# A change to a kernel

A Trainium2 kernel in raw Bass. Each change is traced through the code before it is run; then its result is given, and at the end why.

## The inputs

From the reference program:

~~~python
D_MODEL = 1024
BATCH = 1
SEQ = 512
DEPTH = 2
N_A = DEPTH // 2
N_B = DEPTH - N_A
H_A = 4
DK_A = D_MODEL // H_A
DV_A = 2 * DK_A
WIDTH_A = H_A * DV_A
CHUNK = 128
ROPE_BASE_A = 10000.0
H_B = 16
QK_NOPE = 128
QK_ROPE = 64
V_HEAD = 128
Q_LORA = 768
KV_LORA = 512
WIDTH_B = H_B * V_HEAD
Q_BLOCK = 128
ROPE_BASE_B = 10000.0
IN_A = H_A * DK_A * 2 + WIDTH_A + WIDTH_A
IN_B = Q_LORA + WIDTH_B
DEEPNORM_ALPHA = (2.0 * DEPTH) ** 0.25
DEEPNORM_BETA = (8.0 * DEPTH) ** -0.25
DEPTH_2 = 1
MIX_WIDTH = D_MODEL
POOL_WIDTH = MIX_WIDTH // 2
POOL_WINDOWS = (2, 4, 8, 16)
N_POOL_GROUPS = len(POOL_WINDOWS)
POOL_GROUP = POOL_WIDTH // N_POOL_GROUPS
NA_WIDTH = MIX_WIDTH - POOL_WIDTH
NA_HEAD_DIM = 64
NA_HEADS = NA_WIDTH // NA_HEAD_DIM
GRID_W = 64
WIN_ROWS = 8
WIN_COLS = 16
COL_BLOCK = 16
COL_BAND = 2 * WIN_COLS
N_COL_BLOCKS = GRID_W // COL_BLOCK
D_FF = 4 * D_MODEL
IN_WIDTH = POOL_WIDTH + 3 * NA_WIDTH
EPS = 1e-6
_drawn_inputs = setup_inputs
def setup_inputs(seed=0):
    out = dict(first_inputs(seed))
    for name, value in second_inputs(seed + 1).items():
        if name != "x":
            out[name + "_2"] = value
    return out
def setup_inputs(seed=0):
    import zlib
    import numpy as np
    out = dict(_drawn_inputs(seed))
    spreads = {}
    factors = {'b_q_norm': 8.0,
     'kv_norm': 8.0,
     'norm_mix_g_2': 4.723,
     'norm_mlp_g_2': 3.364,
     'final_g_2': 2.868}
    for name, (base, spread) in spreads.items():
        noise = np.random.default_rng([zlib.crc32(name.encode()), seed]).standard_normal(out[name].shape)
        drawn = base * np.exp(spread * noise) if base else spread * noise
        out[name] = __import__('jax').numpy.asarray(drawn.astype(out[name].dtype))
    for name, factor in factors.items():
        out[name] = (out[name] * factor).astype(out[name].dtype)
    return out
~~~

## The kernel

This version passes the check below. Parts that the changes do not touch are left out, as marked.

~~~python
from collections import namedtuple
from contextlib import ExitStack
import numpy as np
import concourse.bass as bass
from concourse import mybir
F32 = mybir.dt.float32
F32R = mybir.dt.float32r
BF16 = mybir.dt.bfloat16
ALU = mybir.AluOpType
ACT = mybir.ActivationFunctionType
AX = mybir.AxisListType.X
P = 128
SEQ = 512
DM = 1024
TT = SEQ // P
KX = DM // P
# ... lines 17 to 19 left out
MASKED = -1e30
HA, DKA, DVA = 4, 256, 512
# ... lines 22 to 25 left out
PAIRS = HB // 2
SCALE_B = float(NOPE + ROPE) ** -0.5
# ... lines 28 to 31 left out
BLK = 16
# ... lines 33 to 35 left out
BAND_START = [min(max(j * BLK - 8, 0), GRID - BAND) for j in range(NBLK)]
# ... lines 37 to 43 left out
PANEL = 2304
PAN = 2048
# ... lines 46 to 50 left out
L0 = M0 + 3 * PAIRS
WO = L0 + 8
UP = WO + 4
END = UP + 16
# ... lines 55 to 64 left out
AO = Seven(2, 0, 0, END, 0, (8, 8, 8, 8), ((0, 1), (2, 3), (4, 5), (6, 7), (0, 1), (2, 3), (6, 7)))
BO = Seven(2, 14, 14, END + 8, 8, (36, 36, 36, 36), ((2, 3), (4, 5), (6, 7), (0, 1), (2, 3), (4, 5), (6, 7)))
# ... lines 67 to 69 left out
GATHERS, COPIES = 16, 4
# ... lines 71 to 78 left out
SPLITS = 9
# ... lines 80 to 86 left out
MORE = 2 * (SPLITS * HA - B0)
# ... lines 88 to 106 left out
def program(nc, t, out):
    with ExitStack() as ctx:
# ... lines 109 to 115 left out
        bank = [ctx.enter_context(nc.psum_tensor(f"bank{i}", [P, 512], F32)) for i in range(8)]
        stage = [sb(f"stage{i}", [P, PANEL]) for i in range(2)]
# ... lines 118 to 264 left out
        w_hi = sem("w_hi")
        w_lo = sem("w_lo")
# ... lines 267 to 277 left out
        xt_t = sem("xt_t")
        xt_hi = sem("xt_hi")
        xt_lo = sem("xt_lo")
        y_done = sem("y_done")
# ... lines 282 to 396 left out
        d_sum = sem("d_sum")
# ... lines 398 to 400 left out
        d_ev = sem("d_ev")
# ... lines 402 to 461 left out
        up_r1, up_s3, up_s2, up_s4 = (hid[:, 16 + 2 * k:18 + 2 * k, :].rearrange("p t (a n) -> p (t a) n", a=2)
# ... lines 463 to 481 left out
        def parts(p):
            if p in APART:
                return whi_a, wlo_a
            i = (p + sum(p > b for b in APART)) % 2
            return whi[i], wlo[i]
# ... lines 487 to 509 left out
        def _(sp):
            def load(p, width=PAN, n=0):
                if p >= 2:
                    sp.wait_ge(w_lo, 2 * n + 2 * (p - 1))
# ... lines 514 to 517 left out
            for c, r in enumerate(FIRST_W):
                sp.dma_start(stage[0][:, r], t["w"][0, :, r]).then_inc(first[c] if c < 4 else a_ld[0], 16)
# ... lines 520 to 547 left out
            def seven_load(st, d):
                f, g = divmod(d, st.dq)
                if d >= 3:
                    sp.wait_ge(d_tlo, 2 * (st.at + d - 2))
                if g == 0 and SUMMED[f] is not None:
                    sp.wait_ge(t_sum, 16 * st.ready[SUMMED[f]])
                sp.dma_start(seven_stage(st, d)[:, 0:PAN], seven_panel(st, f, g)).then_inc(d_ld[(st.at + d) % 3], 16)
# ... lines 555 to 562 left out
            for p in range(B0, M0 - 1):
                if p < B0 + 2:
                    sp.wait_ge(d_tlo, 2 * (AO.at + 13 + p - B0))
# ... lines 566 to 580 left out
            sp.wait_ge(w_lo, 2 * (L0 - 1))
            seven_load(BO, 0)
            store(PAIRS - 2)
            sp.wait_ge(w_lo, 2 * L0)
# ... lines 585 to 598 left out
            for p in range(L0, L0 + 6):
                if p < L0 + 2:
                    sp.wait_ge(d_tlo, 2 * (BO.at + 13 + p - L0))
# ... lines 602 to 621 left out
            def up_load(n):
# ... lines 623 to 626 left out
                elif n < 3:
                    sp.wait_ge(w_lo, 2 * (WO + 2 + n))
# ... lines 629 to 640 left out
            for d in range(7 * DN.dq):
                if d < 3:
                    sp.wait_ge(d_tlo, 2 * (DN.at + d - 2))
# ... lines 644 to 651 left out
        def _(pool):
            def split_lo(p, width=PAN, n=0):
                for s in range(2):
                    pool.wait_ge(w_hi, 2 * n + (MORE + 2 * p + s + 1))
                    r = slice(s * width // 2, (s + 1) * width // 2)
                    hi, lo = parts(p)
                    pool.tensor_tensor(lo[:, r], stage[p % 2][:, r], hi[:, r].bitcast(F32), ALU.subtract
                                       ).then_inc(w_lo, 1)
# ... lines 660 to 664 left out
            def sum_step(st, i, copies, base):
# ... lines 666 to 668 left out
                elif k == 1:
                    add_to_sum(st, 2, g, block_panel(st, 3, g), copies[0], 0)
                elif k == 2:
# ... lines 672 to 678 left out
            def weights_lo(st, d):
                hi, lo = seven_parts(st, d)
                for b in range(2):
                    r = slice(b * PAN // 2, (b + 1) * PAN // 2)
                    pool.wait_ge(d_thi, 2 * (st.at + d) + b + 1)
# ... lines 684 to 696 left out
            for c, r in enumerate(FIRST_W):
                pool.wait_ge(f_hi, c + 1)
                pool.tensor_tensor(wlo[0][:, r], stage[0][:, r], whi[0][:, r].bitcast(F32), ALU.subtract
# ... lines 700 to 703 left out
            for h in range(HA):
                for j in BY_POOL:
                    if h and j != A_B22:
                        head_lo(h, j)
                    if j in (A_B22, A_B11):
                        for i in SUMS_AT.get((h, j), ()):
                            if i < 4:
                                sum_step(AO, i, (4, 8), 0)
                            else:
                                add_to_sum(AO, 1 if i < 6 else 3, i % 2, sum_panel(AO, 0 if i < 6 else 1, i % 2), 8,
                                           4 if i < 6 else 6)
            pool.wait_ge(g_plo, 10 * HA)
            pool.sem_inc(w_lo, 2 * B0 - 10 * HA)
            weights_lo(AO, 0)
            pool.wait_ge(t_sum, 16 * 8)
            pool.wait_ge(w_lo, 2 * (B0 + 1))
# ... lines 720 to 724 left out
            for m in range(3 * PAIRS):
# ... lines 726 to 728 left out
                elif m == 3:
                    up_sum(1, 3)
                if 3 <= m < 11:
                    sum_step(BO, m - 3, (28, 28), 16)
# ... lines 733 to 740 stand in the diff
                pool.wait_ge(w_hi, MORE + 2 * p + s // 2 + 1)
                last = pool.tensor_tensor(lo[:, r], stage[p % 2][:, r], hi[:, r].bitcast(F32), ALU.subtract)
                if s % 2:
                    last.then_inc(w_lo, 1)
# ... lines 745 to 752 left out
            for m in range(12):
                if m == 0:
                    band_lo(1)
                if m in (2, 3):
                    quarter(L0 + 6, 2 * (m - 2))
                    quarter(L0 + 6, 2 * (m - 2) + 1)
                if m == 5:
                    band_lo(2)
                if m in (6, 7):
                    quarter(L0 + 7, 2 * (m - 6))
                    quarter(L0 + 7, 2 * (m - 6) + 1)
# ... lines 764 to 780 left out
        def _(pe):
            def panel(p, nk):
                return [w[:, 0:PANEL // nk * nk if nk == KQ else PAN].rearrange("p (k n) -> p k n", k=nk)
                        for w in parts(p)]
            def need(p, n, nk, k):
                if k in (0, nk // 2):
                    pe.wait_ge(w_lo, 2 * n + (2 * p + 1 + (k > 0)))
            def tiles(p, n, nk, parts, moving, lo, hi, before, signal, ready=None):
                wh, wl = panel(p, nk)
                for m in range(lo, hi):
                    before(m)
                    for k in range(nk):
# ... lines 793 to 795 left out
                        if ready:
                            pe.wait_ge(ready[0], k + 1)
                            pe.matmul(parts[m][:, :], wh[:, k, c], moving[0][:, k, :], start=k == 0, stop=False)
                            pe.matmul(parts[m][:, :], wl[:, k, c], moving[0][:, k, :], start=False, stop=False)
                            pe.wait_ge(ready[1], k + 1)
                            last = pe.matmul(parts[m][:, :], wh[:, k, c], moving[1][:, k, :], start=False,
                                             stop=k == nk - 1)
                            continue
                        last = split_dots(pe, parts[m][:, :], wh[:, k, c], wl[:, k, c],
                                          moving[0][:, k, :], moving[1][:, k, :], k == 0, k == nk - 1)
                    last.then_inc(signal, 1)
            def token_tiles(p, n, nk, k0, dst, start, stop, before, signal):
                wh, wl = panel(p, nk)
# ... lines 809 to 829 left out
            def first_product(src, ready, count, round_, p, signal, turned):
                def half(c, q, k0=0, k1=4):
                    wh, wl = panel(p + c, 4)
                    pe.wait_ge(xt_lo, KX * round_ + 2 * q + c + 1)
# ... lines 834 to 859 left out
            def seven(st, d, blocks, dst=None, c0=0, c1=512, start=False):
# ... lines 861 to 864 left out
                for kk in range(PK):
                    if kk % 2 == 0:
                        pe.wait_ge(d_tlo, 2 * (st.at + d) + kk // 2 + 1)
# ... lines 868 to 874 left out
            def seven_free(n, f, last):
# ... lines 876 to 879 left out
                elif f == 6:
                    pe.wait_ge(d_ev, GATHERS * n + last)
# ... lines 882 to 974 left out
            for k in range(KX):
# ... lines 976 to 978 left out
                pe.wait_ge(xt_hi, k + 1)
# ... lines 980 to 984 left out
                pe.wait_ge(xt_lo, k + 1)
# ... lines 986 to 995 left out
            for d in range(13):
# ... lines 997 to 1007 left out
                seven(AO, d, (0, 1)).then_inc(d_pe, 1)
            seven(AO, 13, (0,)).then_inc(d_end, 1)
            turn_x(xres, n_x, 0, 0)
            seven(AO, 13, (1,)).then_inc(d_pe, 1)
# ... lines 1012 to 1020 left out
            for q in range(TT):
                pe.wait_ge(b_clo, q + 1)
                r = slice(q * P, (q + 1) * P)
                for k in range(KX):
                    if q == 0 and k in (0, 3):
                        pe.wait_ge(w_lo, 2 * (M0 - 1) + 1 + (k > 0))
# ... lines 1027 to 1047 left out
            with pe.Fori(0, PAIRS // 2) as it:
                for s in range(2):
# ... lines 1050 to 1089 left out
                    def turn(e, i):
# ... lines 1091 to 1094 left out
                        at = (q - kt) * P + (256 if kt == 3 else 0)
# ... lines 1096 to 1137 left out
            for d in range(13):
# ... lines 1139 to 1145 left out
                seven(BO, d, (0, 1)).then_inc(d_pe, 1)
            seven(BO, 13, (0,)).then_inc(d_end, 1)
            turn_x(h_tok, r_h, 0, 0)
            seven(BO, 13, (1,)).then_inc(d_pe, 1)
# ... lines 1150 to 1205 left out
            def pairs(i):
# ... lines 1207 to 1209 left out
                elif i == 0:
# ... lines 1211 to 1224 left out
            def turns(m):
                if m >= 2:
                    pe.wait_ge(e_tlo, m - 1)
                elif m == 0:
# ... lines 1229 to 1252 left out
            tiles(L0 + 2, 0, KX, O[0:], (xhi, xlo), 0, 2, nothing, l_u)
# ... lines 1254 to 1298 left out
            for q, j in LAST:
                if q == 3:
                    turn_x(h2_tok, r_h, TT, j)
                for b, kk, c in products(q, j):
# ... lines 1303 to 1306 left out
                    if j == 1 and kk == 1:
                        last.then_inc(y_done, 1)
                if (q, j) == (3, 0):
                    last.then_inc(half_done, 1)
            def up_product(i, f):
# ... lines 1312 to 1318 stand in the diff
                for kk in range(PK):
                    c = slice(512 * c0 + kk * P, 512 * c0 + (kk + 1) * P)
                    last = split_dots(pe, bank[4 * (i % 2) + b][:, half * HALF:(half + 1) * HALF], wh[:, c], wl[:, c],
                                      x_hi[:, kk, :], x_lo[:, kk, :], kk == 0, kk == PK - 1)
                return last
            turn_x(h2_tok, r_h, TT, 2)
            pe.wait_ge(xt_hi, 3 * KX + 8)
            for i in range(UPN):
# ... lines 1327 to 1336 stand in the diff
                    last = up_product(i, f)
                    if f == 5 or k == 6:
                        last.then_inc(u_m, 2 if f == 5 and k == 6 else 1)
            for d in range(7 * DN.dq - 2):
# ... lines 1341 to 1343 left out
                elif g == 0 and f >= 4:
# ... lines 1345 to 1351 left out
            pe.wait_ge(d_ev, GATHERS * 2 + 16)
            seven(DN, d + 1, (1,), bank[0][:, 0:256], 256, 512, True).then_inc(d_end, 1)
        @block.scalar
        def _(act):
            def split_hi(p, used=None, count=0, width=PAN, n=0):
# ... lines 1357 to 1359 left out
                for s in range(2):
                    r = slice(s * width // 2, (s + 1) * width // 2)
                    act.activation(parts(p)[0][:, r], stage[p % 2][:, r], ACT.Copy).then_inc(w_hi, 1)
            def copy(dst, src, signal, scale=1.0):
                act.activation(dst, src, ACT.Copy, scale=scale).then_inc(signal, 1)
            def operand_hi(st, d):
# ... lines 1366 to 1368 left out
                if SUM_OF[f] is not None:
                    act.wait_ge(d_sum, st.sums + (2 * UPN + 8 if st is DN else 0) + st.dq * SUM_OF[f] + g + 1)
                copy(operand_parts(st, d)[0], operand(st, d), d_shi)
            def weights_hi(st, d):
                act.wait_ge(d_ld[(st.at + d) % 3], loads(st.at + d))
# ... lines 1374 to 1382 left out
            def up_hi(n, halves=(0, 1)):
                act.wait_ge(d_ld[(UA + n) % 3], loads(UA + n))
                act.wait_ge(d_sum, 19 if n == 2 else up_sums(n // 2) + n % 2 + 1)
                if n >= 3:
                    act.wait_ge(u_m, n - 2)
                for b in halves:
                    r = up_halves(n)[b]
                    copy(up_set(n)[1][:, r], up_set(n)[0][:, r], d_thi)
# ... lines 1391 to 1398 left out
            def copy_step(h, k):
                if k == 0 and h:
                    act.wait_ge(t_copy, 16 * (4 * h + 1))
                if h < 2:
                    i, g = (0, 2, 1, 3)[2 * h + k // 2], k % 2
                    act.dma_start(sum_panel(AO, i, g), block_panel(AO, (0, 3, 2, 1)[i], g)).then_inc(t_copy, 16)
                elif h == 2:
# ... lines 1406 to 1412 left out
            def norms(y0, ln=None, rms=None, squares_to=None, scratch=None, round_=None, next_panel=None, free=None, done=0,
                      free1=None):
                def deviation(q):
                    act.wait_ge(n_mu, TT * ln + q + 1)
                    act.activation(scratch[:, q % 2, :], xres[:, q, :], ACT.Square, bias=small[:, 0, q:q + 1],
                                   accum_out=small[:, 3, q:q + 1]).then_inc(n_ss, 1)
                    act.wait_ge(n_ss, TT * ln + q + 1)
                    act.activation(small[:, 1, q:q + 1], small[:, 3, q:q + 1], ACT.Sqrt, scale=1.0 / DM,
                                   bias=eps[:, 0:1]).then_inc(n_sd, 1)
                def root_mean_square(q):
# ... lines 1423 to 1426 left out
                    act.activation(small[:, 1, 4 + q:5 + q], small[:, 3, 4 + q:5 + q], ACT.Sqrt, scale=1.0 / DM,
                                   bias=eps[:, 1:2]).then_inc(r_sd, 1)
                def transposed(q, columns=(0, 1)):
                    for c in columns:
                        act.wait_ge(xt_t, KX * (round_ - 1) + 2 * q + c + 1)
                        copy(xhi[:, 4 * c:4 * c + 4, q * P:(q + 1) * P],
                             bank[2 * q + c][:, :].rearrange("p (k n) -> p k n", k=4), xt_hi)
                        if round_ == 3:
# ... lines 1435 to 1443 stand in the diff
                    act.wait_ge(d_sum, 19 + sums)
                    copy(up_operand(f)[0], src, xt_hi)
                if ln is None:
                    root_mean_square(0)
                    root_mean_square(1)
                    transposed(0, (0,))
                    root_mean_square(2)
# ... lines 1451 to 1468 stand in the diff
                    deviation(1)
                    split_hi(next_panel, free, done - 1)
                    transposed(0)
# ... lines 1472 to 1477 left out
                else:
                    deviation(0)
                    root_mean_square(0)
                    deviation(1)
                    split_hi(next_panel, free, done - 1)
# ... lines 1483 to 1490 stand in the diff
                    root_mean_square(3)
                    transposed(3)
            xt_view = xres[:, :, :].rearrange("p t (a n) -> p (t a) n", a=2)
            for c, x in enumerate(FIRST_X[0:3]):
                act.dma_start(xt_view[:, x, :], t["xT"][:, x, :]).then_inc(xt_ld[c], 16)
            for c, r in enumerate(FIRST_W):
                act.wait_ge(first[c] if c < 4 else a_ld[0], 16)
                copy(whi[0][:, r], stage[0][:, r], f_hi)
                act.wait_ge(xt_ld[c], 16)
                for k in range(FIRST_X[c].start, FIRST_X[c].stop):
                    copy(xhi[:, k, :], xt_view[:, k, :], xt_hi)
# ... lines 1502 to 1516 left out
            def head(h):
# ... lines 1518 to 1553 left out
                if h == HA - 1:
                    act.wait_ge(a_ot, 4 * h)
                    operand_hi(AO, 0)
                    operand_hi(AO, 1)
# ... lines 1558 to 1561 left out
                def tanh(q):
# ... lines 1563 to 1566 left out
                    act.activation(W[q % 2][:, :], gate[:, q, :], ACT.Tanh, scale=0.5).then_inc(a_th, 1)
                if h + 1 < HA:
                    head_hi(h + 1, AQ, (a_ld[0], 32 * h + 48), (a_m, 7 * h + 6))
                else:
                    act.wait_ge(a_m, 7 * h + 6)
                    weights_hi(AO, 0)
# ... lines 1573 to 1580 left out
                else:
                    act.wait_ge(a_m, 7 * HA)
                    weights_hi(AO, 1)
                    operand_hi(AO, 2)
                    weights_hi(AO, 2)
# ... lines 1586 to 1597 left out
            act.dma_start(rows[:, :, :], t["ln"][0]).then_inc(aux["rows"], 16)
# ... lines 1599 to 1642 left out
            def pairs(it, last=False):
                for s in range(2):
# ... lines 1645 to 1670 left out
                    def exps(e):
                        for i, q in enumerate(Q_ORDER):
                            w = (q + 1) * P
                            at = q * (q + 1) // 2 * P
# ... lines 1675 to 1682 left out
                    def tanh(m):
                        act.wait_ge(m_g, c(2, m + 3))
                        act.wait_ge(m_st[m], 32 * it + (16 * s + 16))
                        act.activation(gt[:, m, :], bank[0][:, :], ACT.Tanh, scale=0.5).then_inc(m_th, 1)
# ... lines 1687 to 1711 left out
            for d in range(2, 14):
# ... lines 1713 to 1716 left out
                if d == 7:
                    act.wait_ge(m_og, 2 * PAIRS + 2)
                    act.dma_start(rows2[:, :, :], t["ln"][1]).then_inc(aux["rows2"], 16)
                    act.dma_start(grow[:, :], t["grow"][0]).then_inc(aux["grow"], 16)
            act.activation(eps[:, 3:4], eps[:, 1:2], ACT.Sqrt)
            norms(TT, ln=1, rms=0, squares_to=h_tok, scratch=mixT[:, 0:4, :].rearrange("p (t a) n -> p t (a n)", a=2),
                  round_=2, next_panel=L0, free=d_pe, free1=d_pe, done=BO.at + 13)
# ... lines 1724 to 1789 left out
            def row_hi(p, s):
# ... lines 1791 to 1796 left out
                act.activation(parts(p)[0][:, r], stage[p % 2][:, r], ACT.Copy).then_inc(w_hi, 1)
# ... lines 1798 to 1812 left out
            for i in range(NS + 3):
                if i < NS:
# ... lines 1815 to 1817 left out
                    for e in range(2):
                        act.activation(nt[:, i % 3, e, :], bank[4 + i % 2][:, e * 256:(e + 1) * 256], ACT.Exp,
                                       scale=-1.0, bias=nsm[:, i % 3, 0, e:e + 1],
# ... lines 1821 to 1885 left out
            def hidden(i):
                act.wait_ge(u_r, i + 1)
                for h in range(2):
                    act.activation(hid[:, UPN * h + i, :], eight[:, 2 * h:2 * h + 2, :].rearrange("p a n -> p (a n)"),
                                   ACT.Relu, scale=1.0 - 2 * h).then_inc(u_s, 1)
# ... lines 1891 to 1893 left out
            for i in range(1, UPN):
# ... lines 1895 to 1900 left out
                up_hi(2 * i + 1)
# ... lines 1902 to 1905 left out
            for d in range(7 * DN.dq):
# ... lines 1907 to 1909 left out
                elif f == 4:
# ... lines 1911 to 1915 left out
                elif d == 2:
                    hidden(UPN - 1)
            squares = hid[:, 0:2 * TT, :].rearrange("p (t a) n -> p t (a n)", a=2)
            def scale_of(q, count):
# ... lines 1920 to 1923 left out
                act.activation(small[:, 1, 4 + q:5 + q], small[:, 3, 4 + q:5 + q], ACT.Sqrt, scale=1.0 / DM,
# ... lines 1925 to 1931 left out
            act.wait_ge(d_ev, GATHERS * 2 + 12)
# ... lines 1933 to 1940 left out
            act.activation(small[:, 1, 0:1], small[:, 3, 2:3], ACT.Sqrt, scale=1.0 / DM,
# ... lines 1942 to 1947 left out
        def _(dve):
            own = Own(dve, dv)
            def lo_of(dst, src, hi, signal):
                dve.tensor_tensor(dst, src, hi.bitcast(F32), ALU.subtract).then_inc(signal, 1)
            def lo_scaled(dst, src, scale, hi, signal):
                dve.scalar_tensor_tensor(out=dst, in0=src, scalar=scale, in1=hi.bitcast(F32), op0=ALU.mult,
                                         op1=ALU.subtract).then_inc(signal, 1)
            def combine(st, d):
# ... lines 1956 to 1961 left out
                elif f == 2:
                    ins = dve.tensor_tensor(a21, a22, a21, ALU.subtract)
                elif f == 3:
                    ins = dve.tensor_tensor(x, x, a22, ALU.add)
                elif f == 5:
# ... lines 1967 to 1969 left out
                ins.then_inc(d_sum, 1)
            def operand_lo(st, d):
                hi, lo = operand_parts(st, d)
                dve.wait_ge(d_shi, st.op + d + 1)
                lo_of(lo, operand(st, d), hi, d_slo)
            def weights_lo(st, d):
                dve.wait_ge(d_tlo, 2 * (st.at + d))
                hi, lo = seven_parts(st, d)
                for b in range(2):
                    r = slice(b * PAN // 2, (b + 1) * PAN // 2)
                    dve.wait_ge(d_thi, 2 * (st.at + d) + b + 1)
                    lo_of(lo[:, r], seven_stage(st, d)[:, r], hi[:, r], d_tlo)
            def remainders(st, d):
                operand_lo(st, d)
                for b in range(2):
                    r = slice(b * PAN // 2, (b + 1) * PAN // 2)
                    dve.wait_ge(d_thi, 2 * (st.at + d) + b + 1)
                    lo_of(seven_parts(st, d)[1][:, r], seven_stage(st, d)[:, r], seven_parts(st, d)[0][:, r], d_tlo)
                    if b == 0 and d + 1 < 7 * st.dq:
                        combine(st, d + 1)
            def gathers(st, n, d):
                wide = st is DN
                dq, x, y = st.dq, kept(st)[:, 0], kept(st)[:, 1]
                def onto(q, c, src, op, first=False, last=False):
# ... lines 1994 to 1996 left out
                    elif last:
# ... lines 1998 to 2002 left out
                    ins.then_inc(d_ev, 1)
                def done(f):
                    dve.wait_ge(d_pe, st.op + dq * (f + 1))
# ... lines 2006 to 2012 stand in the diff
                        onto(2 + a, 1, product(2, a), SUB, first=True)
                if d == at[1]:
                    for a in range(2):
                        onto(a, 1, product(2, a), SUB, first=True)
                if d == at[2]:
                    done(3)
                    dve.wait_ge(d_x, COPIES * n + 4)
                    for a in range(2):
                        dve.tensor_tensor(x[:, a, :], x[:, a, :], product(3, a), SUB).then_inc(d_ev, 1)
                if d == at[3]:
                    dve.wait_ge(d_ev, GATHERS * n + 6)
                    for a in range(2):
                        onto(a, 1, x[:, a, :], SUB)
                if d == at[4]:
                    for a in range(2):
                        dve.tensor_tensor(y[:, a, :], y[:, a, :], x[:, a, :], ADD).then_inc(d_ev, 1)
                if d == at[5]:
                    dve.wait_ge(d_ev, GATHERS * n + 10)
                    for a in range(2):
                        onto(2 + a, 1, y[:, a, :], SUB, last=True)
                if d == at[6]:
                    done(4)
                    onto(0, 0, product(4, 0), ADD, first=True, last=True)
                if d == at[7]:
                    for a in range(2):
                        onto(2 + a, 0, y[:, a, :], ADD, first=True)
                if d == at[8]:
                    onto(1, 0, product(4, 1), ADD, first=True, last=True)
            def up_t2(i):
                dve.wait_ge(d_ld[(UA + 2 * i) % 3], loads(UA + 2 * i))
                x = up_set(2 * i)[0]
                dve.tensor_tensor(x[:, 1536:2048], x[:, 0:512], x[:, 512:1024], ADD).then_inc(d_sum, 1)
            def up_t4(i):
                if i == 0:
                    dve.wait_ge(w_lo, 2 * (WO + 3))
                dve.wait_ge(d_sum, up_sums(i) + 1)
                x, y = up_set(2 * i)[0], up_set(2 * i + 1)[0]
                dve.tensor_tensor(y[:, 1024:1536], x[:, 1536:2048], x[:, 1024:1536], ADD).then_inc(d_sum, 1)
            def up_lo(n, halves=(0, 1)):
                for b in halves:
                    r = up_halves(n)[b]
                    dve.wait_ge(d_thi, 2 * (UA + n) + b + 1)
# ... lines 2055 to 2069 stand in the diff
                            if c == 0:
                                own.mark(dve.tensor_tensor(xres[:, q, w], xres[:, q, w], y, ALU.add))
                            else:
                                own.settle()
                                dve.tensor_tensor(xres[:, q, w], xres[:, q, w], y, ALU.add).then_inc(n_x, 1)
# ... lines 2075 to 2081 stand in the diff
                        dve.wait_ge(d_end, ln + 1)
                    elif q == 3:
                        dve.wait_ge(d_pe, st.op + 14)
                    w = slice(c * 512, (c + 1) * 512)
                    own.mark(dve.scalar_tensor_tensor(out=xres[:, q, w], in0=xres[:, q, w], scalar=1.0,
                                                      in1=bank[st.banks[f][q % 2]][:, :], op0=ALU.mult,
                                                      op1=SUB if f == 5 else ADD, accum_out=mv[:, q, c:c + 1]))
                    own.settle()
                    dve.tensor_scalar(small[:, 0, q:q + 1], mv[:, q, 0:1], mv[:, q, 1:2], -1.0 / DM, ALU.add,
                                      ALU.mult).then_inc(n_mu, 1)
                def centre(q):
                    dve.wait_ge(n_mu, TT * ln + q + 1)
# ... lines 2094 to 2096 left out
                def shift(q):
                    dve.wait_ge(n_sd, TT * ln + q + 1)
# ... lines 2099 to 2101 left out
                                             in1=gb[:, 1, :], op0=ALU.mult, op1=ALU.add).then_inc(n_x, 1)
                def scale(q):
                    dve.wait_ge(r_sd, TT * rms + q + 1)
                    own.mark(dve.reciprocal(small[:, 2, 4 + q:5 + q], small[:, 1, 4 + q:5 + q]))
# ... lines 2106 to 2114 stand in the diff
                def second_lo(q):
                    dve.wait_ge(xt_hi, 3 * KX + (9, 11)[q - 2])
                    lo_of(xlo[:, 4:8, q * P:(q + 1) * P], bank[2 * q + 1][:, :].rearrange("p (k n) -> p k n", k=4),
                          xhi[:, 4:8, q * P:(q + 1) * P], xt_lo)
                def sum_lo(f, src, count):
                    dve.wait_ge(xt_hi, 3 * KX + count)
                    hi, lo = up_operand(f)
                    lo_of(lo, src, hi, xt_lo)
                def block_sum(dst, q, a, b, op, done=0):
                    dve.wait_ge(xt_t, 2 * KX + 2 * q + 2)
                    if done:
                        dve.wait_ge(d_sum, 19 + done)
                    dve.tensor_tensor(dst[:, :, (q - 2) * P:(q - 1) * P], a, b, op).then_inc(d_sum, 1)
# ... lines 2128 to 2139 stand in the diff
                    gather(1)
                    scale(0)
                    scale(1)
                    gather(2)
# ... lines 2144 to 2159 stand in the diff
                    dve.wait_ge(d_sum, 19 + 6)
                    dve.tensor_tensor(up_s4, up_s2, up_x[:, 4:8, :], SUB).then_inc(d_sum, 2)
                    sum_lo(1, up_s3, 15)
# ... lines 2163 to 2165 left out
                elif rms is None:
                    gather(0)
                    centre(0)
                    shift(0)
# ... lines 2170 to 2180 stand in the diff
                    shift(3)
                    transposed(2)
                    transposed(3)
                else:
                    gather(0)
                    centre(0)
# ... lines 2187 to 2202 stand in the diff
                    centre(3)
                    shift(3)
                    transposed(2)
                    scale(3)
# ... lines 2207 to 2216 left out
            for k in range(KX):
                dve.wait_ge(xt_hi, k + 1)
                lo_of(xlo[:, k, :], xt_view[:, k, :], xhi[:, k, :], xt_lo)
# ... lines 2220 to 2235 left out
            def rope_lo(h, a):
                for m in range(2):
                    dve.wait_ge(a_qkhi, 4 * h + (2 * a + m + 1))
                    lo_of(qk_lo[:, 2 * a + m, :], work[:, 2 * m, :], qk_hi[:, 2 * a + m, :], a_qklo)
            def head_lo(h, j, b):
# ... lines 2241 to 2243 left out
                lo_of(lo[:, r], a_staged(h, j)[:, r], hi[:, r], g_dlo)
            def operand_sum(i):
                s1, s3, s2, s4 = [x.rearrange("p t (a n) -> p (t a) n", a=2) for x in (
# ... lines 2247 to 2250 left out
                to, x, y, op = ((s1, a21, a22, ALU.add), (s2, s1, a11, ALU.subtract), (s3, a11, a21, ALU.subtract),
                                (s4, a12, s2, ALU.subtract))[i - 1]
                dve.tensor_tensor(to, x, y, op).then_inc(vs_s, 1)
            def operand_sum_lo(n):
# ... lines 2255 to 2258 left out
                lo_of(to[:, 1], src.rearrange("p t (a n) -> p (t a) n", a=2), to[:, 0], vs_l)
# ... lines 2260 to 2264 left out
            def head(h):
                s0, s1, s2 = a_stage[2], a_stage[1], a_stage[0]
# ... lines 2267 to 2270 left out
                def v_low(q, src):
                    dve.wait_ge(a_vhi, 4 * h + q + 1)
                    lo_of(v_lo[:, q, :], src, v_hi[:, q, :], a_vlo)
# ... lines 2274 to 2277 left out
                def t3():
                    dve.wait_ge(a_ld[0], 32 * h + 32)
                    dve.tensor_tensor(s1, s2, s1, ALU.subtract).then_inc(g_sum, 1)
                def scores_lo():
                    for i, kt in enumerate(S_ORDER):
                        w = SEQ - kt * P
                        dve.wait_ge(a_shi, 4 * h + i + 1)
                        lo_of(s_lo[:, KT_AT[kt]:KT_AT[kt] + w], work[:, kt, 0:w],
                              s_hi[:, KT_AT[kt]:KT_AT[kt] + w], a_slo)
                def plain_lo(j):
                    dve.wait_ge(g_plo, 10 * h + 2 * BY_POOL[j])
                    hi, lo = a_parts(h, j)
                    for b in range(2):
                        r = slice(b * PAN // 2, (b + 1) * PAN // 2)
                        dve.wait_ge(g_hi, 2 * (SPLITS * h + j) + b + 1)
                        lo_of(lo[:, r], a_staged(h, j)[:, r], hi[:, r], g_plo)
# ... lines 2294 to 2328 left out
                dve.tensor_tensor(s0, s2, s0, ALU.subtract).then_inc(g_sum, 1)
# ... lines 2330 to 2344 left out
                if h == HA - 1:
                    operand_lo(AO, 0)
                    operand_lo(AO, 1)
# ... lines 2348 to 2377 left out
                if h == HA - 1:
                    combine(AO, 2)
                    weights_lo(AO, 1)
# ... lines 2381 to 2397 left out
            dve.wait_ge(d_slo, AO.at + 2)
            dve.wait_ge(d_tlo, 2 * (AO.at + 2))
            for d in range(2, 13):
                if d == 4:
                    dve.wait_ge(a_ot, 4 * HA)
                    dve.wait_ge(aux["x"], 16)
                gathers(AO, 0, d)
# ... lines 2405 to 2411 stand in the diff
            lo_of(wkr_lo[:, :], wkr[:, :], wkr_hi[:, :], b_wl)
            dve.wait_ge(b_css, TT)
            dve.tensor_scalar(small[:, 0, 0:TT], small[:, 3, 0:TT], 1.0 / KVLORA, RMS_EPS, ALU.mult, ALU.add
# ... lines 2415 to 2451 left out
            for e in range(2):
                f, other = (slice(ROPE * x, ROPE * x + ROPE) for x in (e, 1 - e))
                lo_of(kr_lo[f, e, :], rtmp[f, 0, :], kr_hi[f, :], b_krlo)
                dve.memset(kr_lo[other, e, :].bitcast(F32), 0.0).then_inc(b_krlo, 1)
            dve.wait_ge(b_krlo, 4)
            def pairs(it, last=False):
                for s in range(2):
# ... lines 2459 to 2463 left out
                    lo_of(qn_lo[:, 0, :], bank[4][:, :], qn_hi[:, 0, :], m_qlo)
                    for e in range(2):
                        f, other = (slice(ROPE * x, ROPE * x + ROPE) for x in (e, 1 - e))
                        dve.wait_ge(m_qhi, c(4, e + 2))
                        lo_of(qr[other, e, :], rtmp[f, 0, :], qr[f, e, :], m_qlo)
                    dve.wait_ge(m_qhi, c(4, 4))
                    lo_of(qn_lo[:, 1, :], bank[5][:, :], qn_hi[:, 1, :], m_qlo)
                    for m in range(2):
                        dve.wait_ge(m_kvhi, c(4, m + 1))
                        lo_of(kn_lo[:, m, :], bank[m][:, :], kn_hi[:, m, :], m_kvlo)
                    for m in range(2):
                        dve.wait_ge(m_kvhi, c(4, m + 3))
                        lo_of(vb_lo[:, 2 * m:2 * m + 2, :].rearrange("p t n -> p (t n)"), bank[2 + m][:, :],
                              vb_hi[:, 2 * m:2 * m + 2, :].rearrange("p t n -> p (t n)"), m_kvlo)
                    def softmax(e):
                        for i, q in enumerate(Q_ORDER):
# ... lines 2480 to 2487 left out
                            dve.tensor_tensor_reduce(bank[4 + q][:, 0:w], bank[4 + q][:, 0:w], added,
                                                     scale=-SCALE_B, scalar=-MASKED, op0=ALU.add, op1=ALU.min,
                                                     accum_out=sm[:, 1, x:x + 1]).then_inc(m_nb, 1)
                        for i, q in enumerate(Q_ORDER):
                            x = 4 * e + q
                            at, w = q * (q + 1) // 2 * P, (q + 1) * P
# ... lines 2494 to 2496 left out
                            dve.tensor_scalar(prob[:, at:at + w], prob[:, at:at + w], sm[:, 3, x:x + 1], 0.5,
                                              ALU.mult, ALU.mult).then_inc(m_p, 1)
                    def turned(e, b):
                        r = slice((0, 512, 896)[b], (512, 896, 1280)[b])
                        dve.wait_ge(m_pthi, c(6, 3 * e + b + 1))
                        lo_of(pt_lo[:, r], bank[1 + e + b][:, 0:r.stop - r.start], pt_hi[:, r], m_ptlo)
# ... lines 2503 to 2605 left out
            def row_lo(p, s):
                (hi, lo), r = parts(p), slice(s * PAN // 4, (s + 1) * PAN // 4)
                dve.wait_ge(w_hi, MORE + 2 * p + s // 2 + 1)
                last = dve.tensor_tensor(lo[:, r], stage[p % 2][:, r], hi[:, r].bitcast(F32), ALU.subtract)
                if s % 2:
                    last.then_inc(w_lo, 1)
# ... lines 2612 to 2619 left out
            for i in range(NS + 2):
                if i < NS:
                    hp, j = steps[i]
                    at = BAND_START[j] - BLK * j + 16
# ... lines 2624 to 2743 left out
def kernel(**inputs):
# ... lines 2745 to 2776 left out
    both = np.concatenate([b22, b21], 2).reshape(8, 2, P, 1024).transpose(0, 2, 1, 3).reshape(8, P, PAN)
# ... lines 2778 to 2781 left out
    at = 0
# ... lines 2783 to 2842 left out
~~~

## The check

Each version is built for the chip and then run in the instruction-level simulator with its race detector on. The run must end, and the outputs must be finite and agree with the reference within bounds. A version can fail by a data race, a semaphore race, a deadlock, NaN or inf, wrong values, a read of memory that it has not written, or a refusal by the build. The simulator fills memory that was never written with NaN and refuses most reads of bytes that still belong to an earlier tile.

## Change 1, to the kernel above

~~~diff
--- before.py
+++ after.py
@@ -733,8 +733,8 @@
                 elif 11 <= m < 23:
                     sum_step(DN, m - 11, (36, 44), 24)
             weights_lo(BO, 0)
-            pool.wait_ge(w_lo, 2 * (L0 + 1))
-            for p in range(L0 + 1, L0 + 6):
+            pool.wait_ge(w_lo, 2 * (L0 + 2))
+            for p in range(L0 + 2, L0 + 6):
                 split_lo(p)
             def quarter(p, s):
                 (hi, lo), r = parts(p), slice(s * PAN // 4, (s + 1) * PAN // 4)
@@ -1312,7 +1312,7 @@
                 n, c0 = (2 * i + 1, UP_ROW[1].index(f)) if f in UP_ROW[1] else (2 * i, UP_ROW[0].index(f))
                 pe.wait_ge(d_tlo, 2 * (UA + n) + (1 if (i, f) == (1, 4) else 2))
                 if i == 0:
-                    pe.wait_ge(xt_lo, 3 * KX + {4: 4, 0: 4, 6: 6, 3: 7, 2: 8, 1: 9, 5: 10}[f])
+                    pe.wait_ge(xt_lo, 3 * KX + {4: 3, 0: 4, 6: 6, 3: 7, 2: 8, 1: 9, 5: 10}[f])
                 b, half = UP_BANK[f]
                 wh, wl = up_set(n)[1:]
                 x_hi, x_lo = up_operand(f)
@@ -1327,10 +1327,10 @@
                 if i >= 2:
                     pe.wait_ge(u_r, i - 1)
                 for k, f in enumerate(UP_TURN if i else UP_FIRST):
-                    if i == 0 and k == 1:
+                    if i == 0 and k == 2:
                         turn_x(h2_tok, r_h, TT, 3)
-                    elif i == 0 and k == 3:
                         pe.wait_ge(d_sum, 20)
+                        pe.wait_ge(xt_hi, 3 * KX + 10)
                         up_product(1, 4)
                     if (i, f) == (1, 4):
                         continue
@@ -1435,9 +1435,12 @@
                             copy(up_x[:, 4 * c:4 * c + 4, q * P:(q + 1) * P],
                                  bank[2 * q + c][:, :].rearrange("p (k n) -> p k n", k=4), xt_hi)
                 def second_hi(q):
+                    if q == 2:
+                        act.wait_ge(d_sum, 19 + 2)
                     act.wait_ge(xt_t, KX * (round_ - 1) + 2 * q + 2)
                     copy(xhi[:, 4:8, q * P:(q + 1) * P], bank[2 * q + 1][:, :].rearrange("p (k n) -> p k n", k=4), xt_hi)
                 def plain(q):
+                    act.wait_ge(d_sum, 19 + (1, 4)[q - 2])
                     act.wait_ge(xt_t, KX * (round_ - 1) + 2 * q + 1)
                     copy(up_a21[:, :, (q - 2) * P:(q - 1) * P], bank[2 * q][:, :].rearrange("p (k n) -> p k n", k=4), xt_hi)
                 def sum_hi(f, src, sums):
@@ -1451,18 +1454,18 @@
                     transposed(0, (1,))
                     act.wait_ge(half_done, 6)
                     up_hi(1)
-                    transposed(1)
+                    transposed(1, (1, 0))
                     root_mean_square(3)
+                    act.wait_ge(y_done, 2 * TT)
+                    up_hi(2, (0,))
                     second_hi(2)
                     plain(2)
-                    act.wait_ge(y_done, 2 * TT)
-                    up_hi(2, (0,))
                     second_hi(3)
                     plain(3)
-                    up_hi(2, (1,))
-                    sum_hi(3, up_s2, 4)
+                    sum_hi(3, up_s2, 5)
                     sum_hi(2, up_r1, 6)
                     sum_hi(1, up_s3, 6)
+                    up_hi(2, (1,))
                     sum_hi(5, up_s4, 8)
                 elif rms is None:
                     deviation(0)
@@ -1483,8 +1486,8 @@
                     transposed(0)
                     root_mean_square(1)
                     split_hi(next_panel + 1, free1, done)
+                    transposed(1)
                     deviation(2)
-                    transposed(1)
                     root_mean_square(2)
                     deviation(3)
                     transposed(2)
@@ -2006,7 +2009,7 @@
                 def product(f, a):
                     return bank[st.banks[f][a]][:, :]
                 at = ((14, 15, 18, 19, 20, 21, 22, 23, 23) if wide else
-                      (8, 9, 10, 11, 11, 12, 12, 14, 13))
+                      (8, 9, 10, 11, 11, 12, 12, 12, 13))
                 if d == at[0]:
                     done(2)
                     for a in range(2):
@@ -2055,15 +2058,14 @@
                     x, hi, lo = up_set(n)
                     lo_of(lo[:, r], x[:, r], hi[:, r], d_tlo)
             def norms(ln=None, rms=None, gb=None, centred=None, result=None, round_=None, panel=None):
-                def panel_lo():
-                    hi, lo = parts(panel)
-                    for s in range(2):
-                        r = slice(s * PAN // 2, (s + 1) * PAN // 2)
-                        dve.wait_ge(w_hi, MORE + 2 * panel + s + 1)
-                        lo_of(lo[:, r], stage[panel % 2][:, r], hi[:, r], w_lo)
-                def gather(q):
+                def panel_lo(p, s):
+                    hi, lo = parts(p)
+                    r = slice(s * PAN // 2, (s + 1) * PAN // 2)
+                    dve.wait_ge(w_hi, MORE + 2 * p + s + 1)
+                    lo_of(lo[:, r], stage[p % 2][:, r], hi[:, r], w_lo)
+                def gather(q, columns=(0, 1)):
                     if ln is None:
-                        for c in range(2):
+                        for c in columns:
                             w = slice(c * 512, (c + 1) * 512)
                             dve.wait_ge(y_done, 2 * q + c + 1)
                             y = bank[2 * q + c][:, :]
@@ -2075,7 +2077,7 @@
                         return
                     st = (AO, BO)[ln]
                     f, c = (5, 1) if q < 2 else (6, 0)
-                    dve.wait_ge(d_ev, GATHERS * ln + (13, 14, 16, 16)[q])
+                    dve.wait_ge(d_ev, GATHERS * ln + (13, 16, 16, 16)[q])
                     if q == 0:
                         dve.wait_ge(d_pe, st.op + 12)
                     elif q == 2:
@@ -2106,9 +2108,10 @@
                     own.settle()
                     dve.scalar_tensor_tensor(out=result[:, q, :], in0=xres[:, q, :], scalar=small[:, 2, 4 + q:5 + q],
                                              in1=grow[:, :], op0=ALU.mult, op1=ALU.mult).then_inc(r_h, 1)
-                def transposed(q):
-                    for c in range(2):
-                        dve.wait_ge(xt_hi, KX * round_ + (2 * q + c + 1 if round_ < 3 else 4 * q + 2 * c + 2))
+                def transposed(q, columns=(0, 1)):
+                    for c in columns:
+                        at = 1 - c if q == 1 and round_ == 3 else c
+                        dve.wait_ge(xt_hi, KX * round_ + (2 * q + c + 1 if round_ < 3 else 4 * q + 2 * at + 2))
                         lo_of(xlo[:, 4 * c:4 * c + 4, q * P:(q + 1) * P],
                               bank[2 * q + c][:, :].rearrange("p (k n) -> p k n", k=4),
                               xhi[:, 4 * c:4 * c + 4, q * P:(q + 1) * P], xt_lo)
@@ -2128,12 +2131,14 @@
                 def turned(q, c):
                     return bank[2 * q + c][:, :].rearrange("p (k n) -> p k n", k=4)
                 def r1(q):
+                    dve.wait_ge(xt_hi, 3 * KX + (10, 12)[q - 2])
                     block_sum(up_r1, q, turned(q, 1), up_a21[:, :, (q - 2) * P:(q - 1) * P], SUB)
                 def s3(q):
-                    dve.wait_ge(xt_hi, 3 * KX + (10, 12)[q - 2])
+                    dve.wait_ge(xt_hi, 3 * KX + 8)
                     block_sum(up_s3, q, up_x[:, 0:4, (q - 2) * P:(q - 1) * P], turned(q, 0), SUB)
                 def s2(q, done):
-                    dve.wait_ge(xt_hi, 3 * KX + (9, 11)[q - 2])
+                    if q == 3:
+                        dve.wait_ge(xt_hi, 3 * KX + 11)
                     block_sum(up_s2, q, turned(q, 1), up_s3[:, :, (q - 2) * P:(q - 1) * P], ADD, done)
                 if ln is None:
                     gather(0)
@@ -2144,16 +2149,18 @@
                     up_t2(1)
                     scale(2)
                     transposed(0)
-                    gather(3)
-                    transposed(1)
+                    gather(3, (0,))
+                    transposed(1, (1,))
+                    gather(3, (1,))
+                    transposed(1, (0,))
+                    s3(2)
+                    s2(2, 1)
                     scale(3)
                     second_lo(2)
-                    s3(2)
-                    s2(2, 1)
+                    r1(2)
+                    s3(3)
+                    s2(3, 4)
                     second_lo(3)
-                    s3(3)
-                    s2(3, 3)
-                    r1(2)
                     r1(3)
                     sum_lo(3, up_s2, 13)
                     sum_lo(2, up_r1, 14)
@@ -2170,11 +2177,13 @@
                     gather(1)
                     centre(1)
                     shift(1)
-                    panel_lo()
-                    transposed(0)
+                    panel_lo(panel, 0)
+                    transposed(0, (0,))
+                    panel_lo(panel, 1)
+                    transposed(0, (1,))
                     gather(2)
+                    transposed(1)
                     centre(2)
-                    transposed(1)
                     shift(2)
                     gather(3)
                     centre(3)
@@ -2187,16 +2196,19 @@
                     shift(0)
                     gathers(BO, 1, 13)
                     gather(1)
+                    scale(0)
                     centre(1)
-                    scale(0)
                     shift(1)
-                    panel_lo()
-                    transposed(0)
+                    panel_lo(panel, 0)
+                    transposed(0, (0,))
+                    panel_lo(panel, 1)
+                    transposed(0, (1,))
                     scale(1)
-                    gathers(BO, 1, 14)
+                    panel_lo(panel + 1, 0)
+                    panel_lo(panel + 1, 1)
                     gather(2)
+                    transposed(1)
                     centre(2)
-                    transposed(1)
                     shift(2)
                     gather(3)
                     scale(2)
@@ -2405,7 +2417,6 @@
                 remainders(AO, d)
             remainders(AO, 13)
             gathers(AO, 0, 13)
-            gathers(AO, 0, 14)
             dve.wait_ge(aux["rows"], 16)
             norms(ln=0, gb=rows, centred=oT[:, 0:8, :].rearrange("p (t a) n -> p t (a n)", a=2), round_=1, panel=B0)
             dve.wait_ge(b_w, 4 + 1)
~~~

### Trace

1. Hunks in order.
 - Pool: wait becomes `w_lo >= 2*(L0+2)`; `split_lo` starts at L0+2.
 - PE `up_product`: f=4 threshold on `xt_lo` goes 4 to 3.
 - PE: `turn_x(...,3)` (banks 6, 7) moves to k==2; `up_product(1, 4)` moves there from k==3, gaining an `xt_hi` wait of 3*KX+10.
 - ACT `second_hi`/`plain`: new `d_sum` waits.
 - ACT round 3: `transposed(1, (1, 0))`, `up_hi(2, ...)` moved, `sum_hi(3)` threshold 5.
 - ACT ln=1: `transposed(1)` precedes `deviation(2)`.
 - DVE `gathers`: at[7] 14 to 12.
 - DVE `panel_lo(p, s)`, `gather(q, columns)`; `d_ev` thresholds (13, 16, 16, 16).
 - DVE `transposed` takes columns; `r1`, `s3`, `s2` waits change.
 - DVE: three norm orders change; both `gathers(..., 14)` calls go.

2. Who supplies `w_lo` for panel L0+1? DVE now runs `panel_lo(panel, 0/1)` and `panel_lo(panel + 1, 0/1)`: four increments, reaching 2*(L0+2). Pool waits for exactly that and starts at L0+2, so no panel is split twice or skipped. The ln=0 branch still does only B0, matching Pool's unchanged `2 * (B0 + 1)`. The lo buffer of L0+1 is guarded by `dve.wait_ge(w_hi, MORE + 2*p + s + 1)`, which follows ACT's `split_hi(next_panel + 1, free1, done)`, the same chain Pool used. SP's load of L0+2 needs 2*(L0+1), reached after L0. Counts agree.

3. `gathers` counts for AO and BO. Increments: at[0] 2, at[1] 4, at[2] 6, at[3] 8, at[4] 10, at[5] 12, at[6] 13. At d=12, at[7] follows: 14, 15. At d=13, at[8] gives 16. Old order gave at[8] 14 and at[7] 15, 16. `gather(0)` needs row 0: 13. `gather(1)` needs row 1 column 0 from at[8]: 16, as the table says. Rows 2 and 3 use 16. Does at[7] read a finished `y`? at[5], earlier in the same call, waits `GATHERS * n + 10`, covering both `y` writes. For `wide`, at[7] and at[8] both stay 23, so DN's order is unchanged. AO's loop reaches d=12 and `gathers(AO, 0, 13)` remains; BO has `gathers(BO, 1, 13)` before `gather(1)`.

4. Could PE overwrite bank 1 (AO product(4, 1)) too early? The turn of q=0 waits on `n_x`, incremented by `shift(0)`, which DVE issues after at[8]. DVE is strict FIFO by the Trainium skill's PSUM page, and the same dependence existed with at[8] earlier in the stream. For BO the turn of q=1 uses banks 2, 3; `r_h` from `scale(1)` follows `gather(1)`'s wait for 16. Hidden PE waits on `d_ev` between 13 and 16, if any, are left out.

5. Deadlock in ln=1? ACT: `transposed(0)`, rms(1), split L0+1, `transposed(1)`, `deviation(2)`. DVE: `panel_lo(L0,0)`, column 0, `panel_lo(L0,1)`, column 1, `scale(1)`, `panel_lo(L0+1)` twice, `gather(2)`, `transposed(1)`. `scale(1)` needs rms(1), which precedes on ACT. `panel_lo(L0+1)` needs the split just after. PE's turn of q=1 needs `r_h` from `scale(1)`, before `transposed(1)` on DVE. If PE multiplies with L0+1 before that turn, its `w_lo` comes from DVE before DVE waits on the turn. `gather(2)` needs `d_end`, raised before PE's turn of q=0. No circle. `scale(0)` ahead of `centre(1)` needs rms(0), which ACT runs before deviation(1).

6. ln=0: `transposed(1)` now precedes `centre(2)`. ACT's deviation(2) waits on DVE only for `n_mu`, raised by `gather(2)` earlier on DVE. Since the old order had `gather(3)` after `transposed(1)` too, ACT cannot need it first. Closed.

7. Round 3 `xt_hi`, relative to 3*KX: q0 gives 1..4. ACT q1 c=1 gives 5, 6; c=0 gives 7, 8. DVE waits `4*q + 2*at + 2` with at = 1-c: c=1 waits 6, c=0 waits 8. Right. Then second_hi(2) 9, plain(2) 10, second_hi(3) 11, plain(3) 12, sums 13..16.

8. Round 3 `d_sum` from 19: s3(2) 20, s2(2) 21, r1(2) 22, s3(3) 23, s2(3) 24, r1(3) 25, s4 27. plain(2) waits 20, plain(3) 23, second_hi(2) 21, s2(3) has done=4 giving 23, `sum_hi(3, up_s2, 5)` 24, others 25 and 27. All match.

9. Bank conflicts ACT against DVE.
 - Bank 4: s3(2), then plain(2) after 20.
 - Bank 5: s2(2), second_hi(2) after 21, second_lo(2) after `xt_hi` 9, r1(2) after 10.
 - Bank 6: s3(3), plain(3) after 23.
 - Bank 7: second_hi(3), whose start has no DVE wait. Which DVE access to bank 7 could overlap? s2(3) waits 11, second_lo(3) waits 11, r1(3) waits 12; `gather(3)` is behind `turn_x(3)`. Closed.
 s3's operand `up_x` columns 0:4 needs q0 and q1 complete: 8, waited.

10. Deadlock in round 3? DVE: `gather(3,(0,))` needs `y_done` 7; `transposed(1,(1,))` needs ACT c=1, before ACT's `y_done` wait; `gather(3,(1,))`, c=0, s3(2), s2(2) need only `turn_x(2)`; `scale(3)` needs rms(3), issued on ACT before second_hi(2). PE k=0 needs `xt_lo` 3, k=1 needs 4, both before `scale(3)`. Then `turn_x(3)`, then 20 and 10, both reachable. `up_hi(2,(0,))` precedes second_hi(2), so the half needed by (1, 4) is split; its lo line is left out, but nothing before it can wait on PE beyond `turn_x(3)`. `up_hi(2,(1,))` waits on nothing later.

11. `up_product(1, 4)` bank? `UP_BANK` is left out; the old wait of `d_sum` 20 covered only bank 4's last reader. Both readers of bank 4, s3(2) (20) and plain(2) (10), are now waited for. At i=0 the same entry then gives bank 0, whose readers ended with `xt_lo` 1.

12. f=4 with `xt_lo` 3: column 1 of q0 and q1 is complete, column 0 of q1 is not. Is its operand the column-1 block? `up_operand` is left out. In `gathers`, product 4 enters one output block only, the role of a12, and `up_s4` names `up_x[:, 4:8, :]` as a12. That supports it. f=0 still waits 4.

13. `gather` split across `transposed(1,(1,))`: the c=1 part still runs `own.settle()` and raises `n_x` once; no count changes.

14. Every printed count agrees. The riskiest new access is `up_product(1, 4)` into bank 4, closed by `pe.wait_ge(xt_hi, 3 * KX + 10)` together with `d_sum` 20. Remaining risk lies in the unseen `up_operand` and `d_ev` users. The forecast is that the version will pass.

Verdict before the run: it passes the check (chance of passing: 82 in 100).

### Result

The version passed the check. It also gave the right result on a Trainium2 chip.

## Why change 1 passed

A near version failed with a data race:

~~~text
PsumBankConflict: PSUM bank conflict (core 0): DVE READ(bank5) and the earlier Activation READ(bank5) both use PSUM bank 5, partitions 0-31, and nothing orders them: the earlier instruction is Activation instruction #874 and engine DVE is only synchronized with Activation instructions through #870.
Prior Instruction I-9285 : ACT Activation wait:S[xt_t]>=22 out=[dt.float32r@xhi_set+2304:[[4096, 128], [512, 4], [1, 128]]] in=[dt.float32@bank5_set:[[512, 128], [1, 512]], 0, 1, 0] func=ActivationFunctionType.Copy  update:S[xt_hi]++1
[cut]
~~~

From that version to this one:

~~~diff
--- before.py
+++ after.py
@@ -1436,7 +1436,10 @@
                                  bank[2 * q + c][:, :].rearrange("p (k n) -> p k n", k=4), xt_hi)
                 def second_hi(q):
+                    if q == 2:
+                        act.wait_ge(d_sum, 19 + 2)
                     act.wait_ge(xt_t, KX * (round_ - 1) + 2 * q + 2)
                     copy(xhi[:, 4:8, q * P:(q + 1) * P], bank[2 * q + 1][:, :].rearrange("p (k n) -> p k n", k=4), xt_hi)
                 def plain(q):
+                    act.wait_ge(d_sum, 19 + (1, 4)[q - 2])
                     act.wait_ge(xt_t, KX * (round_ - 1) + 2 * q + 1)
                     copy(up_a21[:, :, (q - 2) * P:(q - 1) * P], bank[2 * q][:, :].rearrange("p (k n) -> p k n", k=4), xt_hi)
@@ -2135,4 +2138,6 @@
                     block_sum(up_s3, q, up_x[:, 0:4, (q - 2) * P:(q - 1) * P], turned(q, 0), SUB)
                 def s2(q, done):
+                    if q == 3:
+                        dve.wait_ge(xt_hi, 3 * KX + 11)
                     block_sum(up_s2, q, turned(q, 1), up_s3[:, :, (q - 2) * P:(q - 1) * P], ADD, done)
                 if ln is None:
~~~

The easiest place to break is PSUM bank 5 in round 3, which both ACT and DVE read. The rule is on the PSUM skill page and in the message: two engines in one bank and quadrant collide, reads against reads included.

`second_hi(2)` reads `bank[2 * q + 1]`, bank 5, and `s2(2)` reads it through `turned(q, 1)`. `s2(2)` waits only for `xt_t` 22 and `d_sum` 20. The last ACT progress DVE has seen is `xt_hi` 3 * KX + 8, from `s3(2)`, while `second_hi(2)` raises 9. The old kernel was protected by `second_lo(2)` and `s3(2)`, which came before `s2(2)` with waits for 9 and 10, and again by `dve.wait_ge(xt_hi, 3 * KX + (9, 11)[q - 2])` in `s2`; this change moves `s2(2)` ahead of `second_lo(2)`, lowers the wait in `s3` to 8 and removes the one in `s2` for q = 2.

Here ACT waits `act.wait_ge(d_sum, 19 + 2)`, which `s2(2)` raises, so its read comes after. `second_lo(2)` and `r1(2)` then wait for 9 and 10.

The near version lacks that line. Its message names an ACT Copy to `xhi` with `wait:S[xt_t]>=22`, which is `second_hi(2)`, and a DVE read of bank 5, likely `s2(2)`. The same edit orders `plain` on banks 4 and 6, and `dve.wait_ge(xt_hi, 3 * KX + 11)` puts `s2(3)` after `second_hi(3)` on bank 7. Leaving out any one of these alone was not run.

The trace in hindsight. The forecast was right. Step 9 decided it, with the counts of steps 7 and 8: bank 5 is ordered by `d_sum` 21, then `xt_hi` 9 and 10.

Step 9, "`gather(3)` is behind `turn_x(3)`": reversed. `gather(3, (1,))` precedes `scale(3)`, whose `r_h` that turn takes, and `second_hi(3)` waits for `xt_t` 24.

Step 10, "need only `turn_x(2)`": `gather(3, (1,))` also waits for `y_done` 8, and the column 0 remainder and `s3(2)` wait for `xt_hi` 3 * KX + 8. All are reachable.

Steps 4, 6, 10, 11 and 12 rest partly on left-out lines: `d_ev` users, ACT's ln=0 order, `UP_FIRST`, `UP_BANK`, `up_operand`. The pass settles them for the simulator, and the chip run gave the right result.

To carry over. When a change moves reads of a PSUM bank shared by ScalarE and VectorE, or drops a wait between them, list every reader of each bank and find the semaphore that orders each cross-engine pair that shares a quadrant, read against read included.
